# A change to a kernel

A Trainium2 kernel in raw Bass. Each change is traced through the code before it is run; then its result is given, and at the end why.

## The inputs

From the reference program:

~~~python
D_MODEL = 1024
BATCH = 1
SEQ = 256
DEPTH = 2
CONF_WIDTH = 512
CONF_KERNEL = 31
SSM_D_INNER = 1024
SSM_HEADDIM = 64
SSM_HEADS = SSM_D_INNER // SSM_HEADDIM
SSM_GROUPS = 2
SSM_STATE = 128
SSM_CONV = 4
SSM_CHUNK = 128
SSM_XBC = SSM_D_INNER + 2 * SSM_GROUPS * SSM_STATE
ATTN_HEADS = 8
ATTN_HEAD_DIM = 64
ATTN_WIDTH = ATTN_HEADS * ATTN_HEAD_DIM
MOBA_BLOCK = 256
MOBA_TOPK = 3
MOBA_Q_CHUNK = 64
FFN_DENSE = 2816
N_EXPERTS = 8
MOE_TOPK = 2
FFN_EXPERT = 3584
N_BRANCHES = 3
EPS = 1e-6
IN_SPLITS = (2 * CONF_WIDTH, SSM_D_INNER, SSM_XBC, SSM_HEADS, 3 * ATTN_WIDTH, N_BRANCHES * D_MODEL)
IN_WIDTH = 2 * CONF_WIDTH + SSM_D_INNER + SSM_XBC + SSM_HEADS + 3 * ATTN_WIDTH + N_BRANCHES * D_MODEL
kernel_name = 'hybrid_conformer_ssd_moba_moe_block'
~~~

The reference program's inputs, by name, type and shape:

~~~text
x: float32 [1, 256, 1024]
c: float32 [1, 1024]
norm1_w: float32 [2, 1024]
norm2_w: float32 [2, 1024]
ada_w: float32 [2, 1024, 6144]
ada_b: float32 [2, 6144]
w_in: float32 [2, 1024, 8208]
conf_conv_w: float32 [2, 31, 512]
conf_conv_b: float32 [2, 512]
conf_ln_w: float32 [2, 512]
conf_ln_b: float32 [2, 512]
conf_out: float32 [2, 512, 1024]
ssm_conv_w: float32 [2, 4, 1536]
ssm_conv_b: float32 [2, 1536]
ssm_dt_bias: float32 [2, 16]
ssm_A_log: float32 [2, 16]
ssm_D: float32 [2, 16]
ssm_norm_w: float32 [2, 1024]
ssm_out: float32 [2, 1024, 1024]
attn_out: float32 [2, 512, 1024]
mix_out: float32 [2, 1024, 1024]
ffn_w_gate: float32 [1, 1024, 2816]
ffn_w_up: float32 [1, 1024, 2816]
ffn_w_down: float32 [1, 2816, 1024]
moe_router_w: float32 [1, 1024, 8]
moe_router_b: float32 [1, 8]
moe_w_gate: float32 [1, 8, 1024, 3584]
moe_w_up: float32 [1, 8, 1024, 3584]
moe_w_down: float32 [1, 8, 3584, 1024]
final_norm_w: float32 [1024]
~~~

## The kernel

This version passes the check below. Parts that the changes do not touch are left out, as marked.

~~~python
import concourse.bass as bass
from concourse import mybir
from contextlib import ExitStack
P = 128
D_MODEL, SEQ, DEPTH = 1024, 256, 2
KT = D_MODEL // P
TT = SEQ // P
CONF_WIDTH, CONF_TAPS = 512, 31
CT = CONF_WIDTH // P
HEADS_S, GROUPS = 16, 2
DI = 1024
XT = 12
SSM_TAPS = 4
HEADS_A, DH = 8, 64
IN_WIDTH = 8208
DT_COL = 3584
FFN_DENSE, FFN_EXPERT, EXPERTS = 2816, 3584, 8
# ... lines 18 to 23 left out
ADA_CHUNKS = 24
# ... lines 25 to 29 left out
HALF, QUARTER = 64, 32
# ... lines 31 to 50 left out
    plan, last, fills, nxt = {}, {}, [0] * SLOTS, 0
# ... lines 52 to 58 left out
        last[slot] = key
# ... lines 60 to 68 left out
def trunk(nc, x_cols, c_cols, par_cols, ada_units, dense_units, moe_units, out):
    fp32, i32 = mybir.dt.float32, mybir.dt.int32
    ALU, ACT, AX = mybir.AluOpType, mybir.ActivationFunctionType, mybir.AxisListType
    ds = bass.ds
    ORDER, PLAN, LAST, FILLS = ring_plan()
    UNIT, AT = expert_units()
    ctx = ExitStack()
    with ctx:
        def sb(name, shape, dt=fp32):
            return ctx.enter_context(nc.sbuf_tensor(name, shape, dt))
        def sem(name):
            return ctx.enter_context(nc.semaphore(name))
        ring = sb("ring", [P, SLOTS, 2048])
        proj = sb("proj", [P, 64, SEQ])
        aring = sb("aring", [P, ADA_SLOTS, 2048])
        xT = sb("xT", [P, KT, SEQ])
        hT = sb("hT", [P, KT, SEQ])
        sq = sb("sq", [P, KT, SEQ])
        xc = sb("xc", [P, XT, SEQ])
# ... lines 88 to 93 left out
        heads = sb("heads", [P, 1536])
        cbm = sb("cbm", [P, GROUPS, TT, P])
        ident = sb("ident", [P, P])
        ones = sb("ones", [P, P])
        triu = sb("triu", [P, P])
        striu = sb("striu", [P, P])
        amask = sb("amask", [P, 384])
        slot_f = sb("slot_f", [P, SEQ])
# ... lines 102 to 107 stand in the diff
        rs = sb("rs", [P, 3, SEQ])
        dts = sb("dts", [P, 5, TT, HEADS_S])
# ... lines 110 to 117 stand in the diff
        ps = ctx.enter_context(nc.psum_tensor("ps", [P, 8, 512], fp32))
        at, views = 0, {}
# ... lines 120 to 133 left out
        merged = hT
        hm = proj[:, 0:4, :].rearrange("p (b j) n -> p b j n", b=2)
        sil = proj[:, 4:6, :]
# ... lines 137 to 149 stand in the diff
                 + [proj[:, 48:56, :].rearrange("p a n -> p (a n)"), proj[:, 56:64, :].rearrange("p a n -> p (a n)"),
                    xc[:, 0:8, :].rearrange("p a n -> p (a n)"), misc[:, :], sq[:, :, :].rearrange("p a n -> p (a n)")])
# ... lines 152 to 170 left out
        rt = cdec[:, :, :].rearrange("p a b -> p (a b)")[:, 0:20 * TT * EXPERTS].rearrange(
            "p (i t e) -> p i t e", t=TT, e=EXPERTS)
        swap = heads[:, SEQ:2 * SEQ]
        OTHERS = EXPERTS - 1
# ... lines 175 to 180 stand in the diff
        unit_s = sem("expert_unit_consumed")
        esil_s = sem("expert_silu")
# ... lines 183 to 191 left out
        cst_s = sem("consts_made")
# ... lines 193 to 207 left out
        stk_s = sem("stacked_identity_made")
# ... lines 209 to 272 left out
        htm_s = sem("h_tm_ready")
# ... lines 274 to 276 left out
        rx_s = sem("router_exp")
        cum_s = sem("slots_mm")
# ... lines 279 to 284 stand in the diff
        gu_s = sem("gate_up_mm")
        sil_s = sem("silu_ready")
        hm_s = sem("h_mid_ready")
        dn_s = sem("down_mm")
        ye_s = sem("y_evacuated")
# ... lines 290 to 296 left out
        CF0 = 2
        def released(key):
            kind, l, a = key
# ... lines 300 to 349 left out
        def by_rows(eng, count, body):
            with eng.If(count <= HALF):
                body(HALF)
            with eng.Else():
                with eng.If(count <= P):
                    body(P)
                with eng.Else():
                    body(SEQ)
                eng.nop()
# ... lines 359 to 361 left out
        def expert_loop(eng, expert, between=None):
            def on(regs):
                return nc.snap(regs, engines=own, min_val=0, max_val=SEQ)
            own = [eng.engine]
            tag = f"experts_{eng.engine.name}"
            index, now, past = (nc.alloc_registers(f"{tag}_{what}", engines=own) for what in ("index", "now", "past"))
            nc.regs_mov(index, 0)
            nc.regs_mov(now, eng.value_load(cnt[0:1, 1:2], min_val=0, max_val=SEQ))
            nc.regs_mov(past, 0)
            tail, head, end = f"{tag}_tail", f"{tag}_head", f"{tag}_end"
            eng.br(head)
            places, to_form = {}, {}
            if between is not None:
                with nc.body(tail, valid_engines=own):
                    following = nc.snap(index, engines=own, min_val=1, max_val=EXPERTS - 1)
                    coming = on(now)
                    def place(size):
# ... lines 379 to 389 stand in the diff
                    to_form[SIZES[i + 1]] = eng.br_cond(count > SIZES[i], f"{tag}_{SIZES[i + 1]}",
                                                        f"{tag}_over_{SIZES[i - 1]}" if i else f"{tag}_{SIZES[0]}")
            for size, at in places.items():
                to_form[size].branch_hint(at)
# ... lines 394 to 400 stand in the diff
                    eng.br_lt(index, EXPERTS, on_true=tail if between is not None else head,
                              on_false=f"{tag}_{n}_last").branch_hint(ahead)
                with nc.body(f"{tag}_{n}_last", valid_engines=own):
                    eng.br(end)
            nc.switch_bb(end)
        @block.sync
        def _(sp):
            for i, a in enumerate(ADA_ORDER):
                sp.dma_start(ada_first[i], ada_units[a]).then_inc(afirst[i], 16)
                if i == 1:
                    sp.dma_start(xT[:, :, :], x_cols.rearrange("p (k n) -> p k n", k=KT)).then_inc(x_in_s, 16)
            for i, key in enumerate(ORDER):
                slot, _, before = PLAN[key]
                if before is not None:
                    sp.wait_ge(*released(before))
# ... lines 416 to 508 left out
        def _(pe):
# ... lines 510 to 639 left out
            for l in range(DEPTH):
# ... lines 641 to 778 left out
                if l == 0:
# ... lines 780 to 798 left out
                    pe.wait_ge(ye_s, 1)
                    pe.wait_ge(ared_s, ADA_CHUNKS - ADA_FIRST // 2)
                    for m in range(KT):
                        pe.wait_ge(cf_s, m + 1)
# ... lines 803 to 805 left out
                        last.then_inc(c_s, 1)
# ... lines 807 to 809 left out
            for t in range(TT):
                for m in range(KT):
                    last = nc.tensor.transpose(ps[:, 3 + 2 * t + m // 4, (m % 4) * P:(m % 4 + 1) * P],
                                               hT[:, m, t * P:(t + 1) * P], ident[:, :])
                last.then_inc(htr_s, 1)
                if t == 0:
# ... lines 816 to 867 stand in the diff
                        for t0, rows in blocks:
# ... lines 869 to 894 left out
                    def down_rows(g):
                        pe.wait_ge(ehte_s, S0 + g + 1)
                        for h in range(2):
                            w = rows1(arrived(("d", g, h)))
                            for t0, rows in blocks:
                                for i in range(2):
# ... lines 901 to 903 left out
                                    for c in range(max(2, P // rows)):
                                        dst, cols = y_bank(0, t0, rows, c)
# ... lines 906 to 908 left out
                    gate(0)
# ... lines 910 to 924 stand in the diff
                def quarter_rows(n):
                    def product(kind, g, bank):
# ... lines 927 to 949 left out
                    def down_quarter(g):
                        pe.wait_ge(ehte_s, S0 + g + 1)
                        for h in range(2):
                            w = rows1(arrived(("d", g, h)))
                            for i in range(2):
                                for c in range(2):
                                    r0 = n * (2 * c + i)
# ... lines 957 to 960 left out
                    pe.wait_ge(stk_s, 1)
                    gate(0)
# ... lines 963 to 977 stand in the diff
                def weights_stationary(n):
# ... lines 979 to 993 left out
                    def down_wide(g):
                        pe.wait_ge(whm_s, L0 + 4 * g + 4)
                        for h in range(2):
                            w = rows1(arrived(("d", g, h)))
                            for t, (t0, rows) in enumerate(token_blocks(n)):
                                for i in range(2):
                                    j = 2 * h + i
                                    for c in range(max(2, P // rows)):
                                        dst, cols = y_bank(t, t0, rows, c)
# ... lines 1003 to 1005 left out
                    for g in range(GE):
                        for j in range(4):
# ... lines 1008 to 1043 stand in the diff
                for t in range(TT):
                    last = nc.tensor.transpose(ps[:, 4 + 2 * (m // 4) + t, (m % 4) * P:(m % 4 + 1) * P],
                                               hT[:, m, t * P:(t + 1) * P], ident[:, :])
# ... lines 1047 to 1049 left out
        def _(act):
            a_ = nc.scalar.activation
            def norm_squares(ni):
                for i in range(KT // 2):
                    if ni == 0:
                        act.wait_ge(x_in_s, 16)
                    elif ni % 2:
                        act.wait_ge(mg_s, 8 * (ni - 1) + 12 + i + 1)
# ... lines 1058 to 1064 stand in the diff
            act.wait_ge(c_in_s, 16)
            a_(ccol[:, :], craw, ACT.Silu).then_inc(ccol_s, 1)
            act.wait_ge(cz_s, 1)
            a_(czero[:, :, 0:1].rearrange("p k n -> p (k n)"), craw, ACT.Silu).then_inc(ccol_s, 1)
            def ada_evac(q):
# ... lines 1070 to 1072 left out
                a_(asum[:, q % 2, :], ps[:, 3 + q, :], ACT.Copy).then_inc(aev_s, 1)
# ... lines 1074 to 1100 left out
            for l in range(DEPTH):
# ... lines 1102 to 1146 left out
                for i in range(12):
# ... lines 1148 to 1161 left out
                    if 1 <= i <= 4:
                        for h in (2 * i - 2, 2 * i - 1):
                            act.wait_ge(ptr_s, HEADS_A * l + h + 1)
                            a_(pT[:, h % 2, :], ps[:, 5 + h % 2, 0:384], ACT.Copy).then_inc(pte_s, 1)
                    if i == 4:
                        for g in range(GROUPS):
                            act.wait_ge(stt_s, 2 * l + g + 1)
                            a_(prev[:, g, :], ps[:, 5 + g, :], ACT.Copy).then_inc(prev_s, 1)
# ... lines 1170 to 1174 left out
                for g in range(GROUPS):
                    act.wait_ge(yz_s, 4 * l + 2 * g + 2)
                    a_(ysq[:, 4 * g:4 * g + 4, :], proj[:, Z + 4 * g:Z + 4 * g + 4, :], ACT.Square).then_inc(gsq_s, 1)
# ... lines 1178 to 1187 left out
            for t in range(TT):
                act.wait_ge(htr_s, t + 1)
                for hf in range(2):
                    last = a_(h_tm[:, t, hf * 512:(hf + 1) * 512], ps[:, 3 + 2 * t + hf, :], ACT.Copy)
# ... lines 1192 to 1199 stand in the diff
                    if g >= 2:
                        act.wait_ge(ehm_s, S0 + g - 1)
                    a_(silx[:, g % 2, 0:width], ps[:, 0, 0:width], ACT.Silu).then_inc(esil_s, 1)
                def rows_h_T(g, width):
# ... lines 1204 to 1206 left out
                    a_(hmt[:, g % 2, 0:width], ps[:, 4 + g % 2, 0:width], ACT.Copy).then_inc(ehte_s, 1)
                def part_copy(g):
# ... lines 1209 to 1211 left out
                    a_(silx[:, g % 2, :], ps[:, 0, :], ACT.Copy).then_inc(esil_s, 1)
# ... lines 1213 to 1215 left out
                if n == QUARTER:
                    part_copy(0)
                    for g in range(1, GE):
                        part_copy(g)
                        quarter_silu(g - 1)
                        if g == 1:
                            after = count_after(act, e)
                    quarter_silu(GE - 1)
                    act.sem_inc(wsil_s, 4 * GE)
                elif n <= P:
                    width = 4 * n
# ... lines 1227 to 1235 left out
                else:
                    for g in range(GE):
# ... lines 1238 to 1245 left out
                        if g == 1:
                            after = count_after(act, e)
                    act.sem_inc(esil_s, GE)
                    act.sem_inc(ehte_s, GE)
                    act.sem_inc(qsil_s, GE)
                act.wait_ge(unit_s, E0 + UNITS)
                if n <= HALF:
                    a_(ysb[:, 0, 0:512], ps[:, 2, :], ACT.Copy).then_inc(ye_s, 1)
# ... lines 1254 to 1258 left out
            for m in range(KT):
                act.wait_ge(nx_s, KT * 2 * DEPTH + m + 1)
                a_(hT[:, m, :], sq[:, m, :], ACT.Copy, scale=pcol[:, 0, R_FN + m:R_FN + m + 1]).then_inc(h_s, 1)
            for q in range(2 * TT):
                act.wait_ge(fin_s, q + 1)
                a_(o_tm[:, q % 2, (q // 2) * 512:(q // 2 + 1) * 512], ps[:, 4 + q, :], ACT.Copy).then_inc(o_s, 1)
        @block.vector
        def _(dve):
            v = nc.vector
            steps = [0]
            def then_wait(ins):
                steps[0] += 1
                ins.then_inc(vst, 1)
# ... lines 1272 to 1285 stand in the diff
                dve.wait_ge(atr_s, (ADA_CHUNKS * l + 2 * q - ADA_FIRST) // 2 + 1)
                v.tensor_reduce(dst[:, 4 * q:4 * q + 4],
                                ps[:, ada_bank(l, q), :].rearrange("p (a b) -> p a b", a=4),
                                AX.X, ALU.add).then_inc(ared_s, 1)
            def modulation_bias(l, q0, q1, src):
                dve.wait_ge(ared_s, (ADA_CHUNKS * l + 2 * q1 - ADA_FIRST) // 2)
                c0, c1 = 4 * q0, 4 * q1
                then_wait(v.tensor_tensor(modc[:, c0:c1], src[:, c0:c1], pcol[:, l, R_ADA + c0:R_ADA + c1], ALU.add))
# ... lines 1294 to 1300 left out
            def factor(l, part):
                s0, w0 = (8, R_N1) if part == 0 else (32, R_N2)
                then_wait(v.scalar_tensor_tensor(acolw[:, part, :], modc[:, s0:s0 + KT], 1.0,
# ... lines 1304 to 1307 left out
            def rms_inverse(ni):
                dve.wait_ge(st_s, ni + 1)
                v.tensor_scalar(rs[:, 0, :], ps[:, 2, 0:SEQ], 1.0 / D_MODEL, EPS, ALU.mult, ALU.add).then_inc(var_s, 1)
# ... lines 1311 to 1367 left out
            for l in range(DEPTH):
# ... lines 1369 to 1498 left out
                if l == 0:
# ... lines 1500 to 1509 left out
                    for m in range(KT):
                        dve.wait_ge(c_s, m + 1)
                        v.scalar_tensor_tensor(xT[:, m, :], ps[:, 6 + m % 2, 0:SEQ], modc[:, 40 + m:41 + m], xT[:, m, :],
                                               ALU.mult, ALU.add).then_inc(cf_s, 1)
                    dve.wait_ge(cf_s, CF0 + KT)
# ... lines 1515 to 1520 stand in the diff
            logits = R[0]
            for pick, (m_, mask_) in enumerate(((2, 10), (3, 11))):
                then_wait(v.tensor_reduce(rt[:, m_, :, 0:1], logits, AX.X, ALU.max))
# ... lines 1524 to 1560 stand in the diff
                then_wait(v.tensor_tensor(order_m, weight.unsqueeze(1).broadcast_to(square),
                                          weight.unsqueeze(2).broadcast_to(square), ALU.is_gt))
                then_wait(v.tensor_reduce(rank, order_m, AX.X, ALU.add))
            def places():
                then_wait(v.tensor_scalar(place, rank, -2.0, 2.0 * OTHERS - 1.0, ALU.mult, ALU.add))
                then_wait(v.scalar_tensor_tensor(place, rank, 2.0, place, ALU.mult, ALU.min))
                then_wait(v.tensor_tensor(order_m, slot_f[:, 0:OTHERS].unsqueeze(2).broadcast_to(square),
                                          place.unsqueeze(1).broadcast_to(square), ALU.is_equal))
# ... lines 1569 to 1627 stand in the diff
                    for g in range(GE):
                        dve.wait_ge(esil_s, S0 + g + 1)
                        dve.wait_ge(unit_s, E0 + AT["u", g, 1] + 1)
                        if g >= 2:
# ... lines 1632 to 1644 stand in the diff
                    def part_copy(g):
                        dve.wait_ge(unit_s, E0 + AT["u", g, 1] + 1)
# ... lines 1647 to 1655 left out
                    part_copy(0)
# ... lines 1657 to 1670 stand in the diff
                    for g in range(GE):
                        for j in range(4):
                            dve.wait_ge(wsil_s, L0 + 4 * g + j + 1)
                            if g >= 2 and j == 0:
# ... lines 1675 to 1700 stand in the diff
def column_units(w, width):
    k, n = w.shape
    return w.reshape(k // P, P, n // width, width).transpose(2, 1, 0, 3).reshape(n // width, P, k // P * width)
# ... lines 1704 to 1728 left out
    def rows(v):
        return np.broadcast_to(v, (P,) + v.shape)
# ... lines 1731 to 1768 left out
~~~

## The check

Each version is built for the chip and then run in the instruction-level simulator with its race detector on. The run must end, and the outputs must be finite and agree with the reference within bounds. A version can fail by a data race, a semaphore race, a deadlock, NaN or inf, wrong values, a read of memory that it has not written, or a refusal by the build. The simulator fills memory that was never written with NaN and refuses most reads of bytes that still belong to an earlier tile.

## Change 1, to the kernel above

~~~diff
--- before.py
+++ after.py
@@ -102,6 +102,12 @@
         par = sb("par", [P, sum(n for _, n in COLUMNS)])
         ccol = sb("ccol", [P, KT])
         stk = sb("stk", [P, QUARTER])
+        stk2 = sb("stk2", [P, HALF])
+        row_of = sb("row_of", [P, 4])
+        slot_of_row = sb("slot_of_row", [P, 4, EXPERTS])
+        token_slot = sb("token_slot", [P, 2, TT])
+        token_gate = sb("token_gate", [P, 2, TT])
+        first_slot = sb("first_slot", [1, EXPERTS], i32)
         modc = sb("modc", [P, 48])
         modn = sb("modn", [P, 48])
         acolw = sb("acolw", [P, 2, KT])
@@ -110,8 +116,6 @@
         acum = sb("acum", [P, TT, HEADS_S])
         dec = sb("dec", [P, 2, HEADS_S])
         smx = sb("smx", [P, 2, 4, 2])
-        key9 = sb("key9", [P, TT, EXPERTS + 1])
-        gate9 = sb("gate9", [P, TT, EXPERTS + 1])
         cntf = sb("cntf", [1, EXPERTS + 2])
         cnt = sb("cnt", [1, EXPERTS + 2], i32)
         turn = sb("turn", [1, EXPERTS], i32)
@@ -137,13 +141,16 @@
         hmx = proj[:, 0:8, :].rearrange("p (b j) n -> p b j n", b=2)
         hmt = proj[:, 0:8, :].rearrange("p (b j) n -> p b (j n)", b=2)
         ysb = proj[:, 8:16, :].rearrange("p (t a) n -> p t (a n)", t=TT)
-        xg = proj[:, 16:24, :]
-        h_tm = proj[:, 24:32, :].rearrange("p (t a) n -> p t (a n)", t=TT)
-        p_m = proj[:, 32:34, :]
-        pg_m = proj[:, 34:36, :]
+        xg = hT
+        h_tm = proj[:, 0:8, :].rearrange("p (t a) n -> p t (a n)", t=TT)
+        xg_all = proj[:, 16:36, :].rearrange("p a n -> p (a n)").rearrange("p (k n) -> p k n", k=KT)
         pgT = proj[:, 36:38, :]
         silx = proj[:, 38:42, :].rearrange("p (b j) n -> p b (j n)", b=2)
         hst = proj[:, 42:46, :].rearrange("p (b j) n -> p b (j n)", b=2)
+        p_all = proj[:, 38:42, :].rearrange("p (t a) n -> p t (a n)", t=TT)
+        slots = proj[:, 42:44, :].rearrange("p a n -> p (a n)")
+        slot_rows = proj[:, 46:48, :]
+        gate_rows = cbm.rearrange("p g t n -> p (g t n)").rearrange("p (a n) -> p a n", a=2)
         o_tm = proj[:, 24:32, :].rearrange("p (t a) n -> p t (a n)", t=TT)
         eslot = ([aring[:, i, :] for i in range(ADA_SLOTS)] + [extra[:, :]]
                  + [ring[:, i, :] for i in range(SLOTS)]
@@ -175,6 +182,7 @@
         order_m = swap[:, 0:OTHERS * OTHERS].rearrange("p (a b) -> p a b", a=OTHERS)
         order_t = swap[:, 64:64 + TT * OTHERS * OTHERS].rearrange("p (t a b) -> p t a b", t=TT, a=OTHERS)
         order_c = swap[:, 192:256].rearrange("p (a b) -> p a b", a=8)
+        picks = heads[:, 2 * SEQ:4 * SEQ].rearrange("p (a n) -> p a n", a=2)
         gr = xc[:, 0:6, :].rearrange("p (a b) n -> p a b n", a=3)
         full = [sem(f"ring_full{s}") for s in range(SLOTS)]
         efull = [sem(f"expert_slot_full{s}") for s in range(EXP_SLOTS)]
@@ -279,6 +287,11 @@
         rk_s = sem("slots_ready")
         ord_s = sem("expert_order_ready")
         p_s = sem("gather_matrix")
+        xg_s = sem("expert_tokens_ready")
+        row_s = sem("token_rows_mm")
+        rows_s = sem("token_rows_ready")
+        gate1_s = sem("token_gates_ready")
+        pk_s = sem("scatter_picks")
         pg_s = sem("scatter_matrix")
         c_s = sem("aux_bank_mm")
         cf_s = sem("aux_bank_free")
@@ -379,11 +392,11 @@
                         if size != SIZES[0]:
                             places[size] = eng.mark_branch_hint_location()
                     by_size(eng, coming, place)
-                    between(following, coming)
+                    between(following, coming, on(past))
                     eng.br(head)
             with nc.body(head, valid_engines=own):
                 e = nc.snap(index, engines=own, min_val=0, max_val=EXPERTS - 1)
-                count, before = on(now), on(past)
+                count = on(now)
                 to_form[SIZES[-1]] = eng.br_cond(count > SIZES[-2], f"{tag}_{SIZES[-1]}", f"{tag}_over_{SIZES[-3]}")
             for i in range(len(SIZES) - 3, -1, -1):
                 with nc.body(f"{tag}_over_{SIZES[i]}", valid_engines=own):
@@ -394,7 +407,7 @@
             for n in SIZES:
                 with nc.body(f"{tag}_{n}", valid_engines=own):
                     ahead = eng.mark_branch_hint_location()
-                    after = expert(n, e, before)
+                    after = expert(n, e)
                     nc.regs_mov(past, count)
                     nc.regs_mov(now, after)
                     nc.regs_add(index, index, 1)
@@ -816,52 +829,67 @@
                     narrow_sums(DEPTH, EXPERTS).then_inc(lg_s, 1)
             pe.wait_ge(mk_s, 1)
             mask = rt[:, 12, :, :]
-            mm(ps[:, 1, 0:8], striu[:, :], mask[:, 0, :], start=True, stop=True)
-            mm(ps[:, 1, 8:16], ones[:, :], mask[:, 0, :], start=True, stop=False)
-            mm(ps[:, 1, 8:16], striu[:, :], mask[:, 1, :], start=False, stop=True)
-            mm(ps[:, 1, 16:24], ones[:, :], mask[:, 0, :], start=True, stop=False)
-            mm(ps[:, 1, 16:24], ones[:, :], mask[:, 1, :], start=False, stop=True).then_inc(cum_s, 1)
-            C_BASE, PER = KT, 1 + 2 * KT
-            def gather(free_at, n):
-                for m in range(KT):
-                    pe.wait_ge(cf_s, free_at + m)
+            below = rt[:, 13, :, :]
+            def token_sums(c0, terms):
+                for i, (weights, values) in enumerate(terms):
+                    last = mm(ps[:, 1, c0:c0 + EXPERTS], weights[:, :], values, start=(i == 0), stop=(i == len(terms) - 1))
+                return last
+            lower = [(ones, below[:, t, :]) for t in range(TT)]
+            token_sums(0, lower + [(striu, mask[:, 0, :])])
+            token_sums(8, lower + [(ones, mask[:, 0, :]), (striu, mask[:, 1, :])])
+            token_sums(16, lower)
+            token_sums(24, [(ones, mask[:, t, :]) for t in range(TT)]).then_inc(cum_s, 1)
+            C1, PER = 2 * KT, KT
+            pe.wait_ge(htm_s, TT)
+            for m in range(KT):
+                if m >= 2:
+                    pe.wait_ge(cf_s, CF0 + KT + m - 1)
+                    pe.wait_ge(xg_s, m - 1)
+                for t in range(TT):
+                    pe.wait_ge(p_s, t + 1)
+                    last = mm(ps[:, 6 + m % 2, :], h_tm[:, t, m * P:(m + 1) * P], p_all[:, t, :],
+                              start=(t == 0), stop=(t == TT - 1))
+                last.then_inc(c_s, 1)
+            for values, bank in ((token_slot, 3), (token_gate, 2)):
+                if bank == 2:
+                    pe.wait_ge(gate1_s, 1)
+                for pick in range(2):
                     for t in range(TT):
-                        last = mm(ps[:, 6 + (m + 1) % 2, 0:n], h_tm[:, t, m * P:(m + 1) * P], p_m[:, t, 0:n],
-                                  start=(t == 0), stop=(t == TT - 1))
-                    last.then_inc(c_s, 1)
-            pe.wait_ge(htm_s, TT)
-            pe.wait_ge(p_s, 1)
-            gather(CF0 + C_BASE - 1, SEQ)
-            pe.wait_ge(rk_s, 2)
-            C1 = C_BASE + KT
-            def scatter(n, step, free_at):
-                pe.wait_ge(cf_s, free_at + 2 * step)
-                for c in range(2):
-                    m = step + 4 * c
-                    if n == HALF:
-                        r0 = HALF * c
-                        mm(ps[:, 6 + c, 0:SEQ], ysb[r0:r0 + HALF, 0, step * P:(step + 1) * P], pgT[r0:r0 + HALF, 0, :],
-                           start=True, stop=True).then_inc(c_s, 1)
-                        continue
-                    for st in range(n // P):
-                        last = mm(ps[:, 6 + c, 0:SEQ], ysb[:, st, m * P:(m + 1) * P], pgT[:, st, :],
-                                  start=(st == 0), stop=(st == n // P - 1))
-                    last.then_inc(c_s, 1)
-            def gather_next(following, count):
-                pe.wait_ge(p_s, following + 1)
-                with pe.If(count <= P):
-                    gather(following * PER + CF0 + C1 + KT - PER, P)
-                with pe.Else():
-                    gather(following * PER + CF0 + C1 + KT - PER, SEQ)
-            def expert(n, e, before):
+                        c0 = (TT * pick + t) * P
+                        last = mm(ps[:, bank, c0:c0 + P], values[:, pick, t:t + 1].broadcast_to([P, P]), ident[:, :],
+                                  start=True, stop=True)
+                last.then_inc(row_s, 1)
+            pe.wait_ge(rk_s, 1)
+            def scatter(n):
+                for step in range(4):
+                    for c in range(2):
+                        m = step + 4 * c
+                        dst = ps[:, 4 + 2 * (step // 2) + c, (step % 2) * SEQ:(step % 2 + 1) * SEQ]
+                        if n == HALF:
+                            r0 = HALF * c
+                            mm(dst, ysb[r0:r0 + HALF, 0, step * P:(step + 1) * P], pgT[r0:r0 + HALF, 0, :],
+                               start=True, stop=True).then_inc(c_s, 1)
+                            continue
+                        for st in range(n // P):
+                            last = mm(dst, ysb[:, st, m * P:(m + 1) * P], pgT[:, st, :],
+                                      start=(st == 0), stop=(st == n // P - 1))
+                        last.then_inc(c_s, 1)
+            def scatter_done(following, coming, done):
+                pe.wait_ge(pg_s, 2 * following)
+                pe.wait_ge(cf_s, following * PER + CF0 + C1 - PER)
+                pe.wait_ge(ye_s, following + 1)
+                by_rows(pe, done, scatter)
+            def expert(n, e):
                 E0, S0, W0, L0 = e * UNITS, e * GE, e * (3 * GE), e * (4 * GE)
                 def arrived(key):
                     u = AT[key]
                     pe.wait_ge(efull[u % EXP_SLOTS], e * (16 * (UNITS // EXP_SLOTS)) + 16 * (u // EXP_SLOTS + 1))
                     return u
+                def banks_merged():
+                    pe.wait_ge(cf_s, e * PER + CF0 + C1 - 4)
                 def tokens_ready(kind, g, h):
                     if kind == "g" and g == 0:
-                        pe.wait_ge(cf_s, e * PER + CF0 + C1 - 4 * (1 - h))
+                        pe.wait_ge(xg_s, e * KT + 4 * (h + 1))
                 def rows_stationary(n):
                     blocks, width = token_blocks(n), 4 * n
                     def product(kind, g, bank):
@@ -910,15 +938,14 @@
                     up(0)
                     for g in range(1, GE):
                         gate(g)
+                        if g == 1:
+                            banks_merged()
                         h_transpose(g - 1)
                         up(g)
                         if g == 1:
                             after = count_after(pe, e)
-                        if 1 <= g <= 4:
-                            scatter_before(g - 1)
                         down_rows(g - 1)
                     h_transpose(GE - 1)
-                    prepare(n)
                     down_rows(GE - 1)
                     pe.sem_inc(wgu_s, 3 * GE)
                     return after
@@ -963,15 +990,14 @@
                     up(0)
                     for g in range(1, GE):
                         gate(g)
+                        if g == 1:
+                            banks_merged()
                         sum_and_turn(g - 1)
                         up(g)
                         if g == 1:
                             after = count_after(pe, e)
-                        if 1 <= g <= 4:
-                            scatter_before(g - 1)
                         down_quarter(g - 1)
                     sum_and_turn(GE - 1)
-                    prepare(n)
                     down_quarter(GE - 1)
                     pe.sem_inc(wgu_s, 3 * GE)
                     return after
@@ -1008,36 +1034,18 @@
                             tile(g, j)
                         if g == 1:
                             after = count_after(pe, e)
-                        if 1 <= g <= 4:
-                            scatter_before(g - 1)
+                            banks_merged()
                         if g:
                             down_wide(g - 1)
-                    prepare(n)
                     down_wide(GE - 1)
                     pe.sem_inc(eht_s, GE)
                     return after
-                def scatter_before(step):
-                    pe.wait_ge(ye_s, e + 1)
-                    by_rows(pe, before, lambda rows: scatter(rows, step, e * PER + CF0 + C1))
-                def prepare(n):
-                    slot_tiles = (n + P - 1) // P
-                    pe.wait_ge(pg_s, e + 1)
-                    pe.wait_ge(cf_s, e * PER + CF0 + C1 + KT)
-                    for st in range(slot_tiles):
-                        for t in range(TT):
-                            last = nc.tensor.transpose(ps[:, 6, st * SEQ + t * P:st * SEQ + (t + 1) * P],
-                                                       pg_m[:, t, st * P:(st + 1) * P], ident[:, :])
-                    last.then_inc(c_s, 1)
                 if n == QUARTER:
                     return quarter_rows(n)
                 return rows_stationary(n) if n <= P else weights_stationary(n)
-            expert_loop(pe, expert, gather_next)
+            expert_loop(pe, expert, scatter_done)
             last_count = pe.value_load(cnt[0:1, EXPERTS:EXPERTS + 1], min_val=0, max_val=SEQ)
-            pe.wait_ge(ye_s, EXPERTS + 1)
-            def scatter_last(rows):
-                for step in range(4):
-                    scatter(rows, step, PER * EXPERTS + CF0 + C1 - KT)
-            by_rows(pe, last_count, scatter_last)
+            scatter_done(EXPERTS, None, last_count)
             norm_sums(2 * DEPTH)
             for m in range(KT):
                 pe.wait_ge(h_s, 2 * DEPTH * KT + m + 1)
@@ -1058,7 +1066,7 @@
                     elif ni == 2:
                         act.wait_ge(cf_s, CF0 + 2 * i + 2)
                     else:
-                        act.wait_ge(cf_s, CF0 + KT + (1 + 2 * KT) * EXPERTS + 2 * i + 2)
+                        act.wait_ge(cf_s, CF0 + 2 * KT + KT * (EXPERTS - 1) + 2 * i + 2)
                     tiles = slice(i, i + 5, 4) if ni == 2 * DEPTH else slice(2 * i, 2 * i + 2)
                     a_(sq[:, tiles, :], xT[:, tiles, :], ACT.Square).then_inc(sq_s, 1)
             act.dma_start(craw, c_cols[:, :]).then_inc(c_in_s, 16)
@@ -1192,8 +1200,14 @@
                 last.then_inc(htm_s, 1)
             act.wait_ge(re_s, 1)
             a_(rt[:, 8, :, 1:2], rt[:, 8, :, 0:1], ACT.Exp).then_inc(rx_s, 1)
-            act.wait_ge(rk_s, 2)
-            def expert(n, e, before):
+            for m in range(KT):
+                act.wait_ge(c_s, KT + m + 1)
+                a_(xg[:, m, :], ps[:, 6 + m % 2, 0:SEQ], ACT.Copy).then_inc(xg_s, 1)
+            for i, (rows, bank) in enumerate(((slot_rows, 3), (gate_rows, 2))):
+                act.wait_ge(row_s, i + 1)
+                a_(rows, ps[:, bank, :].rearrange("p (a b) -> p a b", a=2), ACT.Copy).then_inc(rows_s, 1)
+            act.wait_ge(rk_s, 1)
+            def expert(n, e):
                 E0, S0, W0, L0 = e * UNITS, e * GE, e * (3 * GE), e * (4 * GE)
                 def rows_silu(g, width):
                     act.wait_ge(unit_s, E0 + AT["g", g, 1] + 1)
@@ -1272,14 +1286,20 @@
                 dve.wait_ge(vst, steps[0])
             for s, n in ((ev_s, 2), (cv_s, CV0), (hm_s, HM0), (dn_s, DN0), (cf_s, CF0)):
                 dve.sem_inc(s, n)
-            v.memset(key9[:, :, EXPERTS:EXPERTS + 1], -1.0)
-            v.memset(gate9[:, :, EXPERTS:EXPERTS + 1], 0.0)
             then_wait(v.memset(cntf[:, :], 0.0))
             v.memset(czero[:, :, :], 0.0).then_inc(cz_s, 1)
             dve.wait_ge(cst_s, 1)
             then_wait(v.tensor_tensor(stk[:, :], ident[:, 0:QUARTER], ident[:, QUARTER:2 * QUARTER], ALU.add))
             then_wait(v.tensor_tensor(stk[:, :], stk[:, :], ident[:, 2 * QUARTER:3 * QUARTER], ALU.add))
+            v.tensor_tensor(stk2[:, :], ident[:, 0:HALF], ident[:, HALF:P], ALU.add)
             v.tensor_tensor(stk[:, :], stk[:, :], ident[:, 3 * QUARTER:P], ALU.add).then_inc(stk_s, 1)
+            dve.wait_ge(stk_s, 1)
+            dve.wait_ge(cst_s, 6)
+            for i, turned in enumerate((stk[:, :], stk2[:, :], ident[:, :])):
+                width = turned.shape[-1]
+                then_wait(v.tensor_tensor(xc[:, 8, 0:width], turned, slot_f[:, 0:width], ALU.mult))
+                then_wait(v.tensor_reduce(row_of[:, i:i + 1], xc[:, 8, 0:width], AX.X, ALU.add))
+            v.tensor_scalar(row_of[:, 3:4], row_of[:, 2:3], float(P), None, ALU.add)
             def bc(ap, n):
                 return ap.unsqueeze(1).broadcast_to([P, n, ap.shape[-1]])
             def ada_reduce(l, q, dst):
@@ -1515,6 +1535,9 @@
                     modulation_bias(1, 0, ADA_CHUNKS // 2, modn)
             R = [rt[:, i, :, :] for i in range(20)]
             narrow_copy(DEPTH)
+            v.memset(xg_all[:, :, 2 * SEQ:], 0.0)
+            v.tensor_copy(slots[:, 0:SEQ], slot_f[:, :])
+            v.tensor_scalar(slots[:, SEQ:2 * SEQ], slot_f[:, :], float(SEQ), None, ALU.add)
             dve.wait_ge(lg_s, 1)
             then_wait(v.tensor_tensor(R[0], ps[:, 2, 0:16].rearrange("p (a b) -> p a b", a=2), bc(rb[:, :], TT), ALU.add))
             then_wait(v.tensor_scalar(R[1], bc(slot_f[:, 0:EXPERTS], TT), -1.0, float(EXPERTS), ALU.mult, ALU.add))
@@ -1524,37 +1547,37 @@
                 then_wait(v.tensor_tensor(R[4], logits, rt[:, m_, :, 0:1].broadcast_to([P, TT, EXPERTS]), ALU.is_equal))
                 then_wait(v.tensor_tensor(R[5], R[4], R[1], ALU.mult))
                 then_wait(v.tensor_reduce(rt[:, 6, :, 0:1], R[5], AX.X, ALU.max))
+                v.tensor_tensor(R[16 + pick], rt[:, 6, :, 0:1].broadcast_to([P, TT, EXPERTS]), R[1], ALU.is_gt)
                 then_wait(v.tensor_tensor(R[mask_], R[1], rt[:, 6, :, 0:1].broadcast_to([P, TT, EXPERTS]), ALU.is_equal))
                 if pick == 0:
                     then_wait(v.scalar_tensor_tensor(R[7], R[10], NEG, logits, ALU.mult, ALU.add))
                     logits = R[7]
+            v.tensor_tensor(R[13], R[16], R[17], ALU.add)
             v.tensor_tensor(R[12], R[10], R[11], ALU.add).then_inc(mk_s, 1)
             v.tensor_tensor(rt[:, 8, :, 0:1], rt[:, 3, :, 0:1], rt[:, 2, :, 0:1], ALU.subtract).then_inc(re_s, 1)
             dve.wait_ge(cum_s, 1)
-            v.tensor_copy(cntf[0:1, 1:2], ps[0:1, 1, 16:17])
-            v.tensor_copy(order_c[:, 0, :], ps[:, 1, 16:24])
-            then_wait(v.scalar_tensor_tensor(R[15], ps[:, 1, 0:16].rearrange("p (a b) -> p a b", a=2), 1.0, R[12],
-                                             ALU.add, ALU.mult))
+            then_wait(v.tensor_tensor(rt[:, 18:20, :, :], rt[:, 10:12, :, :],
+                                      ps[:, 1, 0:16].rearrange("p (a b) -> p a b", a=TT).unsqueeze(1).broadcast_to(
+                                          [P, 2, TT, EXPERTS]), ALU.mult))
+            then_wait(v.tensor_reduce(token_slot[:, :, :], rt[:, 18:20, :, :], AX.X, ALU.add))
+            for t in range(TT):
+                last = v.tensor_scalar(p_all[:, t, :], slots, token_slot[:, 0, t:t + 1], None, ALU.is_equal)
+            then_wait(last)
+            for t in range(TT):
+                v.scalar_tensor_tensor(p_all[:, t, :], slots, token_slot[:, 1, t:t + 1], p_all[:, t, :],
+                                       ALU.is_equal, ALU.add).then_inc(p_s, 1)
+            v.tensor_copy(order_c[:, 0, :], ps[:, 1, 24:32])
+            v.tensor_copy(order_c[:, 7, :], ps[:, 1, 16:24])
+            then_wait(v.tensor_copy(cntf[0:1, 1:2], ps[0:1, 1, 24:25]))
             v.tensor_copy(cnt[:, :], cntf[:, :]).then_inc(rk_s, 1)
-            then_wait(v.tensor_scalar(R[16], R[15], -1.0, None, ALU.add))
-            v.tensor_copy(key9[:, :, 0:1], rt[:, 16, :, 0:1]).then_inc(rk_s, 1)
-            dve.wait_ge(rk_s, 2)
-            for t in range(TT):
-                last = v.tensor_scalar(p_m[:, t, :], slot_f[:, :], key9[:, t, 0:1], None, ALU.is_equal)
-            last.then_inc(p_s, 1)
-            v.memset(pgT[:, :, :], 0.0)
             weight = order_c[:, 1, 1:EXPERTS]
             square = [P, OTHERS, OTHERS]
             rank, place = order_c[:, 2, 0:OTHERS], order_c[:, 3, 0:OTHERS]
             def gates():
                 dve.wait_ge(rx_s, 1)
                 then_wait(v.tensor_scalar(rt[:, 8, :, 2:3], rt[:, 8, :, 1:2], 1.0, None, ALU.add))
-                then_wait(v.reciprocal(rt[:, 8, :, 3:4], rt[:, 8, :, 2:3]))
-                then_wait(v.tensor_tensor(rt[:, 8, :, 4:5], rt[:, 8, :, 1:2], rt[:, 8, :, 3:4], ALU.mult))
-                then_wait(v.tensor_tensor(R[13], R[10], rt[:, 8, :, 3:4].broadcast_to([P, TT, EXPERTS]), ALU.mult))
-                then_wait(v.tensor_tensor(R[14], R[11], rt[:, 8, :, 4:5].broadcast_to([P, TT, EXPERTS]), ALU.mult))
-                then_wait(v.tensor_tensor(R[17], R[13], R[14], ALU.add))
-                v.tensor_copy(gate9[:, :, 0:1], rt[:, 17, :, 0:1])
+                then_wait(v.reciprocal(token_gate[:, 0, :], rt[:, 8, :, 2]))
+                v.tensor_tensor(token_gate[:, 1, :], rt[:, 8, :, 1], token_gate[:, 0, :], ALU.mult).then_inc(gate1_s, 1)
             def ranks():
                 then_wait(v.scalar_tensor_tensor(order_c[:, 1, :], order_c[:, 0, :], float(EXPERTS), slot_f[:, 0:EXPERTS],
                                                  ALU.mult, ALU.subtract))
@@ -1569,59 +1592,64 @@
             def placed(values, dst):
                 then_wait(v.tensor_tensor(order_t[:, 0, :, :], order_m, values.unsqueeze(1).broadcast_to(square), ALU.mult))
                 then_wait(v.tensor_reduce(dst, order_t[:, 0, :, :], AX.X, ALU.add))
-            def placed_tokens(values, dst):
-                squares = [P, TT, OTHERS, OTHERS]
-                then_wait(v.tensor_tensor(order_t, order_m.unsqueeze(1).broadcast_to(squares),
-                                          values.unsqueeze(2).broadcast_to(squares), ALU.mult))
-                then_wait(v.tensor_reduce(dst, order_t, AX.X, ALU.add))
             def counts():
-                placed(order_c[:, 0, 1:EXPERTS], order_c[:, 4, 0:OTHERS])
-                v.tensor_copy(cnt[0:1, 2:EXPERTS + 1], order_c[0:1, 4, 0:OTHERS])
+                v.tensor_copy(order_c[:, 4, 0:1], order_c[:, 0, 0:1])
+                placed(order_c[:, 0, 1:EXPERTS], order_c[:, 4, 1:EXPERTS])
+                dve.wait_ge(rk_s, 1)
+                v.tensor_copy(cnt[0:1, 2:EXPERTS + 1], order_c[0:1, 4, 1:EXPERTS])
             def turns():
                 placed(slot_f[:, 1:EXPERTS], order_c[:, 5, 1:EXPERTS])
                 then_wait(v.memset(order_c[:, 5, 0:1], 0.0))
                 v.tensor_copy(turn[:, :], order_c[0:1, 5, :]).then_inc(ord_s, 1)
-            def keys():
-                placed_tokens(rt[:, 16, :, 1:EXPERTS], key9[:, :, 1:EXPERTS])
-            def expert_gates():
-                placed_tokens(rt[:, 17, :, 1:EXPERTS], gate9[:, :, 1:EXPERTS])
-            steps_between = (ranks, places, counts, turns, gates, keys, expert_gates)
+            def first_slots():
+                v.tensor_copy(order_c[:, 6, 0:1], order_c[:, 7, 0:1])
+                placed(order_c[:, 7, 1:EXPERTS], order_c[:, 6, 1:EXPERTS])
+                v.tensor_copy(first_slot[:, :], order_c[0:1, 6, :])
+            def rows():
+                table = [P, 4, EXPERTS]
+                here = row_of[:, :].unsqueeze(2).broadcast_to(table)
+                v.tensor_tensor(order_t[:, 0:1, :, :].rearrange("p t a b -> p (t a b)")[:, 0:4 * EXPERTS].rearrange(
+                    "p (a b) -> p a b", a=4), order_c[:, 4, :].unsqueeze(1).broadcast_to(table), here, ALU.is_gt)
+                then_wait(v.scalar_tensor_tensor(slot_of_row[:, :, :], order_c[:, 6, :].unsqueeze(1).broadcast_to(table),
+                                                 1.0, here, ALU.add, ALU.add))
+                then_wait(v.tensor_tensor(slot_of_row[:, :, :], slot_of_row[:, :, :], order_t[:, 0:1, :, :].rearrange(
+                    "p t a b -> p (t a b)")[:, 0:4 * EXPERTS].rearrange("p (a b) -> p a b", a=4), ALU.mult))
+                then_wait(v.tensor_scalar(slot_of_row[:, :, :], slot_of_row[:, :, :], -1.0, None, ALU.add))
+            steps_between = (gates, ranks, places, counts, turns, first_slots, rows)
             for m in range(KT):
                 dve.wait_ge(c_s, KT + m + 1)
-                v.tensor_copy(xg[:, m, :], ps[:, 6 + (m + 1) % 2, 0:SEQ]).then_inc(cf_s, 1)
+                v.tensor_copy(xg_all[:, m, 0:2 * SEQ], ps[:, 6 + m % 2, :]).then_inc(cf_s, 1)
                 if m < KT - 1:
                     steps_between[m]()
             dve.wait_ge(ord_s, 1)
-            C1, PER = 2 * KT, 1 + 2 * KT
+            C1, PER = 2 * KT, KT
             def merge(step, products):
                 for c in range(2):
                     m = step + 4 * c
                     dve.wait_ge(c_s, products + 2 * step + c + 1)
-                    v.scalar_tensor_tensor(xT[:, m, :], ps[:, 6 + c, 0:SEQ], modc[:, 40 + m:41 + m],
+                    v.scalar_tensor_tensor(xT[:, m, :], ps[:, 4 + 2 * (step // 2) + c, (step % 2) * SEQ:(step % 2 + 1) * SEQ],
+                                           modc[:, 40 + m:41 + m],
                                            xT[:, m, :], ALU.mult, ALU.add).then_inc(cf_s, 1)
-            def gathered_next(following, count):
+            def merged_next(following, coming, done):
                 def tokens(width):
-                    for m in range(KT):
-                        dve.wait_ge(c_s, following * PER + C1 + KT + 2 + m - PER)
-                        v.tensor_copy(xg[:, m, 0:width], ps[:, 6 + (m + 1) % 2, 0:width]).then_inc(cf_s, 1)
-                with dve.If(count <= P):
-                    tokens(P)
-                with dve.Else():
-                    tokens(SEQ)
-            def expert(n, e, before):
-                def matrices():
-                    for t in range(TT):
-                        v.tensor_scalar(p_m[:, t, :], slot_f[:, :], key9[:, t, ds(e + 1, 1)], None, ALU.is_equal)
-                        if n <= HALF:
-                            last = v.tensor_scalar(pg_m[:, t, 0:P].rearrange("p (a b) -> p a b", b=n),
-                                                   bc(slot_f[:, 0:n], P // n), key9[:, t, ds(e, 1)],
-                                                   gate9[:, t, ds(e, 1)], ALU.is_equal, ALU.mult)
-                            continue
-                        last = v.tensor_scalar(pg_m[:, t, :], slot_f[:, :], key9[:, t, ds(e, 1)], gate9[:, t, ds(e, 1)],
-                                               ALU.is_equal, ALU.mult)
-                    last.then_inc(pg_s, 1)
-                    dve.wait_ge(pg_s, e + 1)
-                    dve.sem_inc(p_s, 1)
+                    first = dve.value_load(first_slot[0:1, ds(following, 1)], min_val=0, max_val=5 * P - width)
+                    v.tensor_copy(xg[:, :, 0:width], xg_all[:, :, ds(first, width)]).then_inc(xg_s, KT)
+                by_rows(dve, coming, tokens)
+                for step in range(4):
+                    merge(step, following * PER + (C1 - PER))
+            def expert(n, e):
+                def matrix():
+                    kind = {QUARTER: 0, HALF: 1}.get(n, 2)
+                    tiles = (n + P - 1) // P
+                    for st in range(tiles):
+                        v.scalar_tensor_tensor(picks, slot_rows, slot_of_row[:, kind + st, ds(e, 1)], gate_rows,
+                                               ALU.is_equal, ALU.mult).then_inc(pk_s, 1)
+                        dve.wait_ge(pk_s, 2 * e + st + 1)
+                        v.tensor_tensor(pgT[:, st, :], picks[:, 0, :], picks[:, 1, :], ALU.add).then_inc(pg_s, 1)
+                        dve.wait_ge(pg_s, 2 * e + st + 1)
+                    if tiles == 1:
+                        dve.sem_inc(pk_s, 1)
+                        dve.sem_inc(pg_s, 1)
                 E0, S0, L0 = e * UNITS, e * GE, e * (4 * GE)
                 def rows_hidden(n):
                     width = 4 * n
@@ -1632,13 +1660,11 @@
                             dve.wait_ge(eht_s, S0 + g - 1)
                         v.tensor_tensor(hst[:, g % 2, 0:width], silx[:, g % 2, 0:width], ps[:, 1, 0:width],
                                         ALU.mult).then_inc(ehm_s, 1)
-                        if 1 <= g <= 4:
-                            merge(g - 1, e * PER + C1)
                         if g == 1:
                             after = count_after(dve, e)
                         if g == 2:
-                            matrices()
-                    prepared(n)
+                            dve.wait_ge(rows_s, 2)
+                            matrix()
                     dve.sem_inc(whm_s, 4 * GE)
                     return after
                 def quarter_hidden(n):
@@ -1657,14 +1683,12 @@
                     for g in range(1, GE):
                         hidden(g - 1)
                         part_copy(g)
-                        if 1 <= g <= 4:
-                            merge(g - 1, e * PER + C1)
                         if g == 1:
                             after = count_after(dve, e)
                         if g == 2:
-                            matrices()
+                            dve.wait_ge(rows_s, 2)
+                            matrix()
                     hidden(GE - 1)
-                    prepared(n)
                     dve.sem_inc(whm_s, 4 * GE)
                     return after
                 def wide_hidden(n):
@@ -1675,26 +1699,19 @@
                                 dve.wait_ge(unit_s, E0 + AT["d", g - 2, 1] + 1)
                             v.tensor_tensor(hmx[:, g % 2, j, 0:n], silx[:, j % 2, 0:n], ps[:, j % 2, SEQ:SEQ + n],
                                             ALU.mult).then_inc(whm_s, 1)
-                        if 1 <= g <= 4:
-                            merge(g - 1, e * PER + C1)
                         if g == 1:
                             after = count_after(dve, e)
                         if g == 2:
-                            matrices()
-                    prepared(n)
+                            dve.wait_ge(rows_s, 2)
+                            matrix()
                     dve.sem_inc(ehm_s, GE)
                     return after
-                def prepared(n):
-                    dve.wait_ge(c_s, e * PER + C1 + KT + 1)
-                    st = (n + P - 1) // P
-                    v.tensor_copy(pgT[:, 0:st, :],
-                                  ps[:, 6, 0:st * SEQ].rearrange("p (a b) -> p a b", a=st)).then_inc(cf_s, 1)
                 if n == QUARTER:
                     return quarter_hidden(n)
                 return rows_hidden(n) if n <= P else wide_hidden(n)
-            expert_loop(dve, expert, gathered_next)
+            expert_loop(dve, expert, merged_next)
             for step in range(4):
-                merge(step, PER * EXPERTS + C1 - KT)
+                merge(step, PER * (EXPERTS - 1) + C1)
             dve.wait_ge(cf_s, CF0 + C1 + PER * EXPERTS)
             rms(2 * DEPTH)
 _INS = ['x_cols', 'c_cols', 'par_cols', 'ada_units', 'dense_units', 'moe_units']
~~~

### Trace

1. Hunks in order.
- Buffers: adds `stk2`, `row_of`, `slot_of_row`, `token_slot`, `token_gate`, `first_slot`; drops `key9`, `gate9`.
- Views: `xg` becomes `hT`, `h_tm` proj 0:8, `xg_all` proj 16:36, `p_all` 38:42, `slots` 42:44, `slot_rows` 46:48, `gate_rows` on `cbm`, `picks` in `heads` 512:1024.
- Semaphores: `xg_s`, `row_s`, `rows_s`, `gate1_s`, `pk_s`. The loop passes `on(past)` to `between`.
- PE: new prefix sums in bank 1, one 512-wide gather in banks 6 and 7, rows in banks 3 and 2, scatter in banks 4 to 7 between experts; `prepare` and `scatter_before` go.
- ACT: copies `xg`, slot rows and gate rows. DVE: setup of `row_of`, global slots, `xg_all`, `matrix`, `merged_next`.

2. Do the global slots hold? `R[1]` is 8 minus e, and `R[16 + pick]` is 1 where e exceeds the chosen expert. Summed over tokens, `below` is thus the number of assignments to lower experts. `token_sums(0, ...)` adds the strict prefix in tile 0, and columns 8:16 add all of tile 0. The values run over 0..511, and `slots` covers 0..511. The groups in bank 1 open and close one after another, so a later start clears bits only and leaves the data. `R[13]` precedes the `R[12]` operation that signals `mk_s` on the FIFO engine. The values hold.

3. Setup: `stk2` is written before the `stk` operation that increments `stk_s`, which DVE awaits. `row_of` becomes p mod 32, p mod 64, p and p+128. `cst_s` reaching 6 depends on lines left out. `xc[:, 8, ...]` is scratch, separated by `then_wait`.

4. Bounds of `xg_all`: 20*256 = 5120 = 8*640 columns. The memset covers 512:640 and the gather copies fill 0:512. Width 64 or 128 from a first slot of at most 512 ends by 640; width 256 means a count above 128, so first is at most 383, under the limit 384. Reads stay inside written bytes.

5. Does DVE overwrite `xg` while PE reads it? `merged_next` itself has no wait. In the rows form DVE has already waited `unit_s` for `AT["u", g, 1]` at the last g; in the wide form, `wsil_s` through the last tile, whose up half it has multiplied. The last reads of `xg` precede those signals, as far as the printed lines reach. ACT's first write comes after `c_s` from the gather, and PE's transposes of `hT` sit earlier on its queue.

6. Counters. Before the gather, `cf_s` is CF0+8 and `c_s` is 8. At m=2 PE needs `cf_s` CF0+9 and `xg_s` 1; at m=7, CF0+14 and 6. After the gather they stand at CF0+16 and 16. For following=1, scatter waits CF0+16 and DVE waits `c_s` 17 to 24; for following=4, `cf_s` CF0+40 and `c_s` 41 to 48; for following=8, CF0+72 and 73 to 80, matching `PER * (EXPERTS - 1) + C1` = 72. The final wait CF0+80 is met, and ACT's norm base is CF0+72. `xg_s` rises 8 per expert and PE waits e*8+4 and e*8+8. `pg_s` is 2 per expert, with one `sem_inc` when a single tile is built. No wait starves here.

7. DVE steps: there are 7 entries for m=0..6, so all run. `gates` needs `rx_s`, which ACT signals before entering its `xg` loop. `cnt[0:1, 2:9]` is written after `rk_s` 1 and before `ord_s`. `first_slot` is followed by waited operations in `rows`, then loaded. Index 7 of `order_c` ends at swap column 256. `order_t` needs 32 of its 49 columns. These close.

8. `matrix`: a row past the count becomes -1 in `slot_of_row`, which no slot equals, so foreign tokens get weight 0. `pgT[:, 0, :]` is fully written, so the removed memset is not missed. `pgT` is overwritten only after DVE has waited on all scatters that read the old one.

9. Row broadcasts: PE writes bank 3 after `htm_s` TT, and bank 2 after `gate1_s`, which follows DVE's logits read of bank 2. The stationary operand is a step-0 broadcast in SBUF, and PE takes its partitions from dim 0. ACT drains both banks before its first expert signal, and down products wait behind ACT through `ehte_s` or `whm_s`.

10. Gather banks: who reads bank 6+m%2? ACT has `act.wait_ge(c_s, KT + m + 1)` and then reads columns 0:256. DVE has `dve.wait_ge(c_s, KT + m + 1)` and then reads the full bank. At m=0 both wait for 9 and read bank 6; at m=1 both wait for 10 and read bank 7. ACT never waits `cf_s` here and DVE never waits `xg_s`, so nothing orders the two reads. PE's wait for both protects only the next write. The Trainium skill's page "PSUM — Partial Sum Buffer" states that two engines on one bank and quadrant at once raise a collision, a ScalarE read against a VectorE read included. As a byte race there is none, since both only read; as a bank conflict it stands.

11. Scatter banks: `dst` is `ps[:, 4 + 2 * (step // 2) + c, ...]`. Product 1 (step 0, c 0) is bank 4 columns 0:256; product 2 is bank 5; product 3 (step 1, c 0) is bank 4 columns 256:512. DVE merges product 1 after `c_s` products+1 and reads bank 4. PE's only `cf_s` wait stands in `scatter_done`, before all eight products; the old per-step wait inside `scatter` is removed. So PE's product 3 may write bank 4 while DVE reads its first half, and products 4, 7 and 8 repeat this on banks 5, 6 and 7. Columns are disjoint, but the same PSUM page says disjoint columns of one bank still collide. DVE normally stands waiting, because PE holds the scatter until ACT's `ye_s`, so the read starts right behind product 1.

12. Could another wait order it? DVE's next wait is for a higher `c_s`, which delays DVE only. PE waits on no DVE signal between product 1 and product 8. No printed line closes it.

13. `banks_merged` waits e*8+CF0+12, meaning steps 0 and 1 are merged and banks 4 and 5 are free before the transposes write them. That place holds, and `y_bank` is left out.

14. Weighing: arithmetic, counters, bounds and buffer lifetimes hold on the printed lines. What remains is two unordered shared-bank accesses: ACT against DVE in the gather, met first, and PE write against DVE read in every scatter. The bytes do not conflict, so a detector that compares only bytes would let the version through. The forecast is a race by PSUM bank conflict, with a pass as the main alternative.

Verdict before the run: it fails with a data race (chance of passing: 42 in 100).

### Result

The version failed with a data race.

~~~text
PsumBankConflict: PSUM bank conflict (core 0): Activation READ(ps) and the earlier DVE READ(ps) both use PSUM bank 6, partitions 0-31, and nothing orders them: the earlier instruction is DVE instruction #836 and engine Activation is only synchronized with DVE instructions through #831.
Prior Instruction I-10652 : DVE TensorCopy wait:S[aux_bank_mm]>=9 out=[dt.float32@proj_set+4096:[[16384, 128], [1, 512]]] in=[dt.float32@ps_set+3072:[[4096, 128], [1, 512]]]  update:S[aux_bank_free]++1
Current Instruction I-8540 : ACT Activation wait:S[aux_bank_mm]>=9 out=[dt.float32@hT_set:[[2048, 128], [1, 256]]] in=[dt.float32@ps_set+3072:[[4096, 128], [1, 256]], 0, 1, 0] func=ActivationFunctionType.Copy  update:S[expert_tokens_ready]++1
~~~

## Trying a fix

Step 10 found this: at m=0, ACT I-8540 and DVE I-10652 both wait `c_s` 9 and read bank 6. ACT must wait for `cf_s`. Step 11's scatter conflict is mended too: DVE waits until both products of each bank have finished.

~~~diff
--- before.py
+++ after.py
@@ -1203,4 +1203,5 @@
             for m in range(KT):
                 act.wait_ge(c_s, KT + m + 1)
+                act.wait_ge(cf_s, CF0 + KT + m + 1)
                 a_(xg[:, m, :], ps[:, 6 + m % 2, 0:SEQ], ACT.Copy).then_inc(xg_s, 1)
             for i, (rows, bank) in enumerate(((slot_rows, 3), (gate_rows, 2))):
@@ -1627,5 +1628,5 @@
                 for c in range(2):
                     m = step + 4 * c
-                    dve.wait_ge(c_s, products + 2 * step + c + 1)
+                    dve.wait_ge(c_s, products + 2 * (step | 1) + c + 1)
                     v.scalar_tensor_tensor(xT[:, m, :], ps[:, 4 + 2 * (step // 2) + c, (step % 2) * SEQ:(step % 2 + 1) * SEQ],
                                            modc[:, 40 + m:41 + m],
~~~

ACT now reads each gather bank after DVE's copy, `cf_s` CF0+9 to CF0+16; PE already waits for both before reusing it. In the scatter, steps 0 and 1 wait for products 3 and 4, steps 2 and 3 for 7 and 8, all issued without a further wait on DVE. No increment count changes, and no awaited increment depends on work behind the wait, so no deadlock is expected. The remaining risk is a second fault in `y_bank`, `slot_f` setup or another left-out line that the first stop hid. Chance of passing: 77 in 100.

The patched version passed the check.

The patched version passed; it was not run on a chip. The patch cures the reported fault: ACT's gather read now follows DVE's copy in each bank. It gives up the simultaneous reads, which were the fault, and the overlap of a merge with the second product in its bank. No run tested the scatter hunk alone. Its wait could instead stand in `scatter`, with PE waiting on `cf_s` before each second product.

## Why change 1 failed

The deciding rule is that two engines must not use one PSUM bank and quadrant at once, reads included; it comes from the PSUM page and the message. In the kernel before the change only DVE read the gather's products.

A chip is exposed too: the page measured ScalarE and VectorE reads of one bank and quadrant raising `PSUM_COLLISION`, mostly with wrong data.

The trace in hindsight. The forecast was right, and step 10 decided it. Step 14 left open whether the detector compares only bytes; the message settles that it also checks banks.

Step 11 named a second fault, in the scatter, which the failing run did not reach (not run alone). The patched version removes it with `products + 2 * (step | 1) + c + 1`, which makes each merge wait for the second product of its own bank.

Steps 3, 5 and 13 rest partly on left-out lines (`cst_s`, the last reads of `xg`, `y_bank`).

To carry over. When a change adds a second reader of a PSUM bank on another engine, and the two share a quadrant, check that a wait, or a chain of waits, puts one read after the other has completed: a shared wait on the producer, or a later writer that waits for both, does not order the two reads. When products are packed two to a bank and share a quadrant, check that the first is not read while the second may still be written.
